# A change to a kernel

A Trainium2 kernel in raw Bass. Each change is traced through the code before it is run; then its result is given, and at the end why.

## The inputs

From the reference program:

~~~python
D_MODEL = 1024
BATCH = 1
SEQ = 1024
DEPTH = 2
DEC_BATCH = 8
DEC_SEQ = 4
PAST_LEN = 4096
PAGE_SIZE = 128
N_MIXERS = 2
N_ATTN_LAYERS = (DEPTH + 1) // 2
N_MLSTM_LAYERS = DEPTH // 2
N_META = 16
EPS = 1e-6
ATT_HEADS = 16
ATT_KV_HEADS = 4
ATT_GROUP = ATT_HEADS // ATT_KV_HEADS
ATT_HEAD_DIM = D_MODEL // ATT_HEADS
WINDOW = 128
ATT_BLOCK = 128
NUM_BUCKETS = 32
MAX_DISTANCE = 128
ML_HEADS = 4
ML_DK = (D_MODEL // 2) // ML_HEADS
ML_DV = D_MODEL // ML_HEADS
ML_CHUNK = 64
GATE_SOFTCAP = 15.0
D_FF = 4 * D_MODEL
kernel_name = "hybrid_swa_sink_mlstm_decoder_step"
~~~

The reference program's inputs, by name, type and shape:

~~~text
x_prompt: float32 [1, 1024, 1024]
x_sample: float32 [8, 4, 1024]
cache_k: float32 [1, 8, 128, 4, 64]
cache_v: float32 [1, 8, 128, 4, 64]
state_C: float32 [1, 8, 4, 128, 256]
state_n: float32 [1, 8, 4, 128]
state_m: float32 [1, 8, 4]
meta_tokens: float32 [16, 1024]
rel_table: float32 [32, 16]
norm_mix: float32 [2, 1024]
norm_mlp: float32 [2, 1024]
attn_w_qkv: float32 [1, 1024, 1536]
attn_q_norm: float32 [1, 64]
attn_k_norm: float32 [1, 64]
attn_sinks: float32 [1, 16]
attn_w_o: float32 [1, 1024, 1024]
mlstm_w_in: float32 [1, 1024, 3072]
mlstm_w_gate: float32 [1, 1024, 8]
mlstm_b_gate: float32 [1, 8]
mlstm_out_norm: float32 [1, 1024]
mlstm_w_out: float32 [1, 1024, 1024]
mlp_w_up: float32 [2, 1024, 4096]
mlp_w_down: float32 [2, 4096, 1024]
~~~

## The kernel

This version passes the check below. Parts that the changes do not touch are left out, as marked.

~~~python
from contextlib import ExitStack
import numpy as np
import concourse.bass as bass
from concourse import mybir
F32 = mybir.dt.float32
F32R = mybir.dt.float32r
ACT = mybir.ActivationFunctionType
ALU = mybir.AluOpType
AX = mybir.AxisListType.X
P = 128
D = 1024
KC = D // P
SEQ, META, NB, NS = 1024, 16, 8, 4
SAMPLE = NB * NS
BLK = 128
NBLK = SEQ // BLK
COL_S = SEQ
COL_M = SEQ + SAMPLE
T = SEQ + SAMPLE + META
TG = 358
TP = 3 * TG
TG1 = COL_M // 3
# ... lines 23 to 26 left out
MH, DK, DV = 4, 128, 256
VH = DV + 1
# ... lines 29 to 36 left out
U_IN = U_MLP0 + 8
U_OUT = U_IN + 24
# ... lines 39 to 45 left out
def outs_through(u):
    if u < U_MLP0:
        return u + 1
    if u < U_IN:
        return N_MLP0 + 2 * (u - U_MLP0) - 6
    if u < U_OUT:
        return N_IN + 1 + (u - U_IN) + 1
# ... lines 53 to 55 left out
def is_down(u):
    return U_MLP0 + 4 <= u < U_IN or U_MLP1 + 4 <= u < U_END
# ... lines 58 to 83 left out
def shape_constants():
    c = {}
    c["ident"] = np.eye(P, dtype=np.float32)
# ... lines 87 to 109 left out
def scan_constant():
    keep = np.ones((MH, TP), np.float32)
    keep[:, 0:SEQ:BLK] = 0.0
    keep[:, COL_S:COL_M:NS] = 0.0
    keep[:, COL_M] = 0.0
# ... lines 115 to 120 left out
CONST_COLS = CONST_AT["head_ones"][0]
CONST_ALL = _n
def build(nc, a, out, scratch):
    with ExitStack() as ctx:
# ... lines 125 to 132 left out
        BUF = 4320
        R5 = R4 + 2 * BUF + 1088
        R6 = R5 + BUF
        RC = R6 + BUF
# ... lines 137 to 139 left out
        def at(name, offset, shape, dt=F32):
            return nc.alloc_sbuf_tensor_at(name, shape, dt, offset=offset)
# ... lines 142 to 175 left out
        at_c = RC + (CONST_COLS * 4 + 31) // 32 * 32
        gains = at("gains", at_c, [P, 5, KC])
        qk_gain = at("qk_gain", at_c + 320, [P, 2])
        gain_rows = at("gain_rows", at_c + 352, [5 * KC, P])
        sinks = at("sinks", at_c + 160, [P, QH])
        nsinks = at("nsinks", at_c + 224, [P, QH])
        eps = at("eps", at_c + 288, [P, 1])
        tokout = [at(f"tokout{i}", at_c + 352 + i * 1024, [P, 256]) for i in range(2)]
        head_ones_r = at("head_ones_r", at_c + 352 + 1024, [P, P], F32R)
        gain_of = (0, 2, 1, 3)
        ident = cst[:, slice(*CONST_AT["ident"])]
        ones = cst[:, slice(*CONST_AT["ones"])]
        head_ones = at("head_ones", at_c + 352 + 512, [P, P])[:, :]
        ps = ctx.enter_context(nc.psum_tensor("ps", [P, 8, 512], F32))
        ssq = at("ssq", at_c + 352 + 2048 + 384 + 96 + KC * 2 * MH * 4, [P, TILES])
        def grp(ap):
            return ap.rearrange("p (g n) -> p g n", g=3)
        def grp1(ap):
            return ap[:, 0:COL_M].rearrange("p (g n) -> p g n", g=3)
# ... lines 195 to 199 left out
        ident_in, gains_in, const_in = sem("ident_in"), sem("gains_in"), sem("const_in")
# ... lines 201 to 210 left out
        x_saved, x1_saved = sem("x_saved"), sem("x1_saved")
# ... lines 212 to 282 left out
        def pe_unit(pe, u, n, hi, lo, sides=None, first_norm=None, side_at=(2, 4, 6), w=TG):
# ... lines 284 to 286 left out
            for k in range(KC):
                if first_norm is not None:
                    pe.wait_ge(norm_lo, part_base(first_norm) + k + 1)
                if sides and k in side_at:
                    sides(side_at.index(k))
# ... lines 292 to 300 left out
        def norm_cols(m):
            return slice(0, COL_M if m == 3 else TP)
# ... lines 303 to 361 left out
        small = [(head_ones, a["const"][:, CONST_COLS:CONST_ALL])]
        for half in range(2):
            small += [(qk_gain[HD * half:HD * half + HD, 0:1], a["attn_q_norm"].rearrange("a d -> d a")),
                      (qk_gain[HD * half:HD * half + HD, 1:2], a["attn_k_norm"].rearrange("a d -> d a"))]
        for s in range(4):
            gp, ip = divmod(s, 2)
            small += [(sinks[:, 4 * s:4 * s + 4].rearrange("p (a b) -> p a b", a=2),
# ... lines 369 to 378 left out
        def x_save(sp, c0, c1):
# ... lines 380 to 382 left out
            sp.dma_start(scratch["x0"][:, :, t], x[:, :, t]).then_inc(x_saved, 16)
# ... lines 384 to 389 left out
        def turn_x_pe(pe, c):
            x_tile_wait(pe, c)
            n = x_rows(c)
            for half in range(2):
# ... lines 394 to 396 left out
                for f in range(4):
                    last = nc.tensor.transpose(ps[:, turn_banks[c][half], f * P:f * P + n],
                                               tok(c)[:, (4 * half + f) * P:(4 * half + f + 1) * P], ident[0:n, 0:n])
# ... lines 400 to 421 left out
        def diag_pool(pool):
            for c in range(TILES):
# ... lines 424 to 433 left out
                nc.gpsimd.tensor_tensor(diag[0:n, c * P:c * P + n], ident[0:n, 0:n],
# ... lines 435 to 450 left out
        def first_group_pe(pe, u, g, sides=None, between=None):
# ... lines 452 to 454 left out
            for k in range(KC):
                if u == 0:
                    pe.wait_ge(norm_hi, KC * g + k + 1)
                if sides:
                    sides(k)
# ... lines 460 to 473 left out
        def gains_pe(pe):
            pe.wait_ge(gains_in, 48)
            nc.tensor.transpose(ps[:, 3, 0:5 * KC], gain_rows[:, :], ident[0:5 * KC, 0:5 * KC]
# ... lines 477 to 553 left out
        def first_units_dve(dve):
# ... lines 555 to 574 left out
            dve.wait_ge(const_in, 16 * len(small))
# ... lines 576 to 582 left out
            dve.wait_ge(x_saved, 32)
# ... lines 584 to 621 left out
        def side_bank(s):
            return 4 if s >= 3 * (V_LAST - 1) else 6 + s % 2
        def qkv_side_pe(pe, u, g):
# ... lines 625 to 630 left out
            if u >= V_UNITS:
                pe.wait_ge(head_lo, u - V_UNITS + 1)
                o = ps[:, side_bank(s), 0:TG]
# ... lines 634 to 636 left out
            else:
                pe.wait_ge(out_free, u + 1)
                src = vT
                for t in range(4 * g, min(4 * g + 4, TILES)):
                    n = x_rows(t)
                    last = nc.tensor.transpose(ps[0:n, side_bank(s), (t % 4) * P:(t % 4) * P + P],
                                               src[:, t * P:t * P + n], ident)
# ... lines 644 to 651 left out
        def qkv_side_act(act, u, groups=range(3)):
            for g in groups:
# ... lines 654 to 659 left out
                nc.scalar.activation(head_rstd[:, g, :], ps[:, side_bank(3 * u + g), 0:TG], ACT.Ln,
# ... lines 661 to 664 left out
        def qkv_act(act):
            for u in range(1, 12):
# ... lines 667 to 671 left out
                if u == V_UNITS:
                    act.wait_ge(const_in, 16 * len(small))
# ... lines 674 to 680 left out
        def qkv_side_dve(dve, u, groups=range(3)):
            for g in groups:
# ... lines 683 to 689 left out
                else:
                    dve.wait_ge(vt_ready, 3 * u + g + 1)
                    if u == 0 and g == 0:
                        dve.wait_ge(x_saved, 32)
                        dve.wait_ge(norm_hi, 3 * KC)
                    n, tiles = (P, 4) if g < 2 else (LAST, 1)
                    nc.vector.tensor_copy(
                        v_tok[0:n, 4 * g:4 * g + tiles, u * P:(u + 1) * P],
                        ps[0:n, side_bank(3 * u + g), :].rearrange("p (t n) -> p t n", t=4)[:, 0:tiles, :]
# ... lines 699 to 722 left out
        def turns_pe(pe, n):
            bank = 6 + n % 2
            if V_TURNS <= n < CACHE_TURNS:
                t0 = 2 * (n - V_TURNS)
                for i, t in enumerate(range(t0, min(t0 + 2, TILES))):
                    nr = x_rows(t)
                    nc.tensor.transpose(ps[0:nr, bank, 2 * BLK + P * i:2 * BLK + P * i + P], vT[:, t * P:t * P + nr],
                                        ident)
            elif CACHE_TURNS <= n < CACHE_TURNS + 2:
                t, nr = cache_src[n - CACHE_TURNS]
                for gp in range(2):
                    nc.tensor.transpose(ps[0:nr, bank, 2 * BLK + P * gp:2 * BLK + P * gp + P],
                                        kn[:, gp, t * P:t * P + nr], ident)
# ... lines 736 to 780 left out
        def line_write(sp):
            sp.wait_ge(line_c, 1)
            sp.dma_start(scratch["line"][:, 0:COPIES, :], line[:, :].unsqueeze(1).to_broadcast([QH, COPIES, LINE])
                         ).then_inc(line_out, 16)
        def bias_read(sp):
            sp.wait_ge(line_out, 16)
            sp.wait_ge(x_saved, 32)
# ... lines 788 to 801 left out
        at_s = at_c + 352 + 2048
# ... lines 803 to 819 left out
        def block_of(n):
            step, b = divmod(n, TILES)
            if b == 0:
                return (COL_M, META), (0, None, 0), BLK, BLK + META, step
            col = BLK * (b - 1)
            if b == 1:
                return (col, BLK), (COL_M, None, META), BLK - META, 2 * BLK, step
# ... lines 827 to 847 left out
        def att_transpose_pe(pe, n):
# ... lines 849 to 852 left out
            for k in range(4):
                bank = 4 + k // 2
                for part, (c0, nk) in enumerate(((k0, npk), (BLK, nq))):
                    if nk:
                        o = ps[0:nk, bank, (k % 2) * 2 * BLK + part * BLK:][:, 0:nq]
                        last = nc.tensor.transpose(o, prob_of(n, slice(0, nq), k, slice(c0, c0 + nk)),
                                                   ident[0:nq, 0:nq])
# ... lines 860 to 969 left out
        def att_scale_pool(pool, n):
# ... lines 971 to 974 left out
            nc.gpsimd.tensor_tensor(pr, pr, stat[0:nq, b3, 4, :].unsqueeze(2).to_broadcast([nq, 4, k1 - k0]),
# ... lines 976 to 1065 left out
        small += [(s_sink[64 * half:64 * half + 64, 0:1],
# ... lines 1067 to 1081 left out
        def spread_dve(dve):
# ... lines 1083 to 1087 left out
            for gp in range(2):
                for par in range(2):
# ... lines 1090 to 1092 left out
                    src = q[rows, 4 * gp:4 * gp + 4, COL_S:COL_M].rearrange("p c (b i) -> p b c i", i=NS)
                    nc.vector.tensor_copy(dst, src).then_inc(q_spread, 1)
        def turn_k_pe(pe, j):
# ... lines 1096 to 1100 left out
            for i in range(4):
                b = 4 * (j % 2) + i
                last = nc.tensor.transpose(ps[:, j % 2, P * i:P * i + P],
                                           k_raw[:, b, P * (j // 2):P * (j // 2) + P], ident)
# ... lines 1105 to 1113 left out
        def sample_bias_pool(pool):
# ... lines 1115 to 1117 left out
            nc.gpsimd.tensor_copy(sb_new[:, :, 0:WIN], s_bias[:, 0:WIN].unsqueeze(1).to_broadcast([P, 4, WIN])
# ... lines 1119 to 1125 left out
        def sample_scores_pe(pe):
# ... lines 1127 to 1129 left out
            for t in range(4):
                for c, ncol, keys in ((0, WIN, lambda gp, b: kcT[:, gp, b, :]),
                                      (WIN, SAMPLE, lambda gp, b: kn[:, gp, COL_S:COL_M])):
# ... lines 1133 to 1156 left out
        def sample_scale_dve(dve):
# ... lines 1158 to 1162 left out
            nc.vector.tensor_tensor(s_prob[:, :, :], s_prob[:, :, :],
                                    s_stat[:, 5, :].unsqueeze(2).to_broadcast([P, 4, SK]), ALU.mult
                                    ).then_inc(ss_dve, 1)
        def sample_turn_pe(pe):
            pe.wait_ge(ss_dve, 8)
            for t in range(4):
                nc.tensor.transpose(ps[:, 7, P * t:P * t + P], s_prob[:, t, 0:WIN], ident)
            for t in range(4):
                last = nc.tensor.transpose(ps[0:SAMPLE, 6, P * t:P * t + P], s_prob[:, t, WIN:SK], ident)
# ... lines 1172 to 1192 left out
        def sample_o(gp, par):
            rows = slice(HD * par, HD * par + HD)
            src = ps[rows, 6, 256 * gp:256 * gp + 256].rearrange("p (b h c i) -> p b h c i", b=NB, h=2, i=NS)
            hi, lo = (o[rows, 4 * gp:4 * gp + 4, COL_S:COL_M].rearrange("p c (b i) -> p b c i", i=NS)
# ... lines 1197 to 1270 left out
        def mlp_cols(layer):
            return (slice(0, T), TG, grp) if layer == 0 else (slice(0, COL_M), TG1, grp1)
        def half_cols(layer):
            return (T if layer == 0 else COL_M) // 2
# ... lines 1275 to 1785 left out
        stage = at("stage", R6, [P, TP])
        qk = at("qk", R3, [P, KC, TP])
        v = at("v", R0, [P, TILES, MH, VH])
# ... lines 1789 to 1800 left out
        sw_s = at("sw_s", R4 + 4096, [P, SAMPLE])
        cst_ = at("c_state", R4 + BUF, [P, MH, VH])
        n0_rows = at("n0_rows", R4 + 2048, [NB * MH, P])
        y_tok = at("y_tok", R2 + 2048, [P, MH, DV])
        y_g = at("y_g", R2 + 6144, [P, KC, P])
        qz = at("qz", R2 + 10240, [P, MH, NB, SAMPLE])
        y_s = at("y_s", R2 + 14336, [P, DV])
        y_gs = at("y_gs", R2 + 15360, [P, KC, SAMPLE])
        c0_a = at("c0_a", R2 + 21536, [P, 3, MH, VH])
        c0_b = at("c0_b", R0 + 2 * MH * VH * 4, [P, NB - 3, MH, VH])
        kb = [at(f"kb{i}", (at_c + 352 + 1152, R4 + 2 * BUF)[i], [P, 2, P], F32R) for i in range(2)]
        k_f = at("k_f", R0, [P, MH, P])
        v_f = at("v_f", R0 + 2048, [P, MH, VH])
        k_hl = at("k_hl", R0 + 32928, [P, MH, P], F32R)
        v_hl = at("v_hl", R0 + 28800, [P, MH, VH + 1], F32R)
        own_batch = at("own_batch", at_c + 3200, [P, NB])
        k_weight = at("k_weight", at_c + 3232, [P, 1])
        k_f_junk = at("k_f_junk", at_c + 3264, [P, NB])
        n_rows = at("n_rows", R0 + 34368 + 1024, [NB * MH + MH, P])
        n_cols = at("n_cols", R0 + 34368 + 1536, [P, NB * MH + MH])
        colv = at("colv", at_c + 352, [P, TILES, 2 * MH])
        mlast = at("mlast", at_c + 352 + 288, [P, MH])
        wk0 = at("wk0", at_c + 352 + 320, [P, MH])
        a_sb = at("a_sb", at_c + 352 + 352, [P, 2, MH])
        yst = at("yst", at_c + 352 + 384, [P, 5, MH])
# ... lines 1826 to 1832 stand in the diff
        bg15 = at("bg15", at_g + 32, [2 * MH, 1])
        causal = cst[:, slice(*CONST_AT["causal"])]
        own_causal = cst[:, slice(*CONST_AT["own_causal"])]
        small += [(bgate[:, :], a["mlstm_b_gate"].rearrange("l g -> g l")),
                  (wg_raw[:, :, :], a["mlstm_w_gate"][0].rearrange("(k p) n -> p k n", p=P))]
        wg_gained, f_moved = sem("wg_gained"), sem("f_moved")
        keep_in, gate_dve, gate_act = sem("keep_in"), sem("gate_dve"), sem("gate_act")
        vt2_ready, v2_taken, og_done, og_out = (sem(s) for s in
            ("vt2_ready", "v2_taken", "og_done", "og_out"))
        og_in = [sem(f"og_in{i}") for i in range(4)]
        o_sig = sem("o_sig")
        v_ones = sem("v_ones")
        cols_in, cols_ready, rows_out, mlast_in, wk0_ready = (sem(s) for s in (
            "cols_in", "cols_ready", "rows_out", "mlast_in", "wk0_ready"))
        bc_in = [sem("bc_in0"), sem("bc_in1")]
        (bc_free, kT_ready, st_ready, dm_ready, decay_ready, sw_ready, kts_ready, qs_ready, num_ready, dd_step,
         sq_ready, z_ready, ln_z, r_ready, ytok_ready, yT_ready, y_ready, yhi_ready, ylo_ready,
         cup_ready, c_new) = (sem(s) for s in (
             "bc_free", "kT_ready", "st_ready", "dm_ready", "decay_ready", "sw_ready", "kts_ready", "qs_ready",
             "num_ready", "dd_step", "sq_ready", "z_ready", "ln_z", "r_ready", "ytok_ready", "yT_ready", "y_ready",
             "yhi_ready", "ylo_ready", "cup_ready", "c_new"))
        (s_in, s_mm, s_masked, s_decay, s_prep, s_n0, qz_ready, c0_in, s_num, s_sq, s_max, s_z, s_ln, s_r, s_y,
         s_turned, s_gated, s_hi, s_lo) = (sem(s) for s in (
             "s_in", "s_mm", "s_masked", "s_decay", "s_prep", "s_n0", "qz_ready", "c0_in", "s_num", "s_sq", "s_max",
# ... lines 1857 to 1860 left out
        sk_step, sk_out, sk_in, sk_hi, sk_lo = den_done, line_out, const_in, ss_exp, ss_dve
# ... lines 1862 to 1906 left out
        def gates_dve2(dve):
# ... lines 1908 to 1917 left out
            do(nc.vector.memset(m_prev[:, COL_M:T], 0.0))
# ... lines 1919 to 1926 left out
            do(nc.vector.memset(jump[:, COL_S:COL_M:NS], NEG))
            do(nc.vector.tensor_copy(u_s[:, :], rows_u[0:MH, COL_S:COL_M]))
            do(nc.vector.tensor_tensor(u_s[:, 0:SAMPLE:NS], u_s[:, 0:SAMPLE:NS], m0[:, :], ALU.max))
            do(nc.vector.tensor_tensor_scan(m_rel[:, COL_M:T], jump[:, COL_M:T], rows_u[0:MH, COL_M:T], 0.0,
# ... lines 1931 to 1933 left out
            do(nc.vector.tensor_tensor_scan(m_rel[:, COL_S:COL_M], jump[:, COL_S:COL_M], u_s[:, :], 0.0,
# ... lines 1935 to 1937 left out
            do(nc.vector.tensor_copy(m_prev[:, BLK:SEQ].rearrange("p (c n) -> p c n", n=BLK),
                                     m_abs[:, BLK - 1:SEQ - 1:BLK].unsqueeze(2).to_broadcast([MH, NBLK - 1, BLK])))
            do(nc.vector.tensor_copy(m_prev[:, COL_S:COL_M].rearrange("p (b n) -> p b n", n=NS),
                                     m0[:, :].unsqueeze(2).to_broadcast([MH, NB, NS])))
# ... lines 1942 to 1952 left out
        def gates_out(pool):
# ... lines 1954 to 1956 left out
            pool.dma_start(out[11][0].rearrange("b h -> h b"), m_abs[:, COL_S + NS - 1:COL_M:NS],
# ... lines 1958 to 1964 left out
        def mlast_load(sp):
            sp.wait_ge(rows_out, 64)
            sp.wait_ge(out_ready, N_IN + 1)
            sp.dma_start(mlast[SAMPLE:LAST, :].unsqueeze(2), line_src(T - 1, [[0, META], [TP, MH], [1, 1]]),
                         allow_slow_non_contiguous=True).then_inc(mlast_in, 16)
        def s_loads(sp):
# ... lines 1971 to 1973 left out
            sp.dma_start(sc[:, 0:1], line_src(2 * MH * TP + COL_S, cols), allow_slow_non_contiguous=True
                         ).then_inc(s_in, 16)
            sp.dma_start(sc[:, 1:2], line_src(3 * MH * TP + COL_S, cols), allow_slow_non_contiguous=True
                         ).then_inc(s_in, 16)
            sp.dma_start(dec_s[:, :], line_src(COL_S, [[TP, MH], [0, SAMPLE], [1, SAMPLE]])).then_inc(s_in, 16)
            sp.dma_start(w_s[:, :, :], line_src(MH * TP + COL_S, [[0, P], [TP, MH], [1, SAMPLE]])
# ... lines 1980 to 1987 left out
                pool.wait_ge(og_out, 16 * (KC - 1))
            elif c == 4:
                pool.wait_ge(out_ready, N_OUT)
            if c > 2 and c != 4:
                pool.wait_ge(bc_free, c - 2)
            pool.dma_start(bc_of(c), line_src(BLK * (c - 1), [[0, P], [TP, 2 * MH], [1, BLK]])
                         ).then_inc(bc_in[(c + 1) % 2], 16)
        def bc_wait(eng, c):
            eng.wait_ge(bc_in[(c + 1) % 2], 16 * ((c + 1) // 2))
        def cols_load(sp, tiles):
            sp.wait_ge(rows_out, 64)
            sp.wait_ge(out_ready, N_IN + 1)
            for t in tiles:
                n = x_rows(t)
                sp.dma_start(colv[0:n, t, :].unsqueeze(2), line_src(2 * MH * TP + t * P, [[1, n], [TP, 2 * MH], [1, 1]]),
                             allow_slow_non_contiguous=True).then_inc(cols_in, 16)
        def cols_dve(dve):
            dve.wait_ge(cols_in, 16 * TILES)
            floor2 = colv[:, 0:NBLK, MH:2 * MH]
            nc.vector.tensor_tensor(floor2, floor2, floor2, ALU.mult).then_inc(cols_ready, 1)
        def in_side_pe(pe, vc, g):
            s = 3 * vc + g
# ... lines 2010 to 2026 stand in the diff
            for h in range(MH):
                nc.tensor.matmul(ps[32 * h:32 * h + 32, 7, 0:P], qk[:, MH + h, COL_S:COL_M], ident,
                                 start=True, stop=True)
            for h in range(MH):
                nc.tensor.matmul(ps[32 * h:32 * h + 32, 7, P:P + SAMPLE], qk[:, MH + h, COL_S:COL_M],
# ... lines 2032 to 2037 stand in the diff
            nc.vector.tensor_tensor(dec_s[:, :], dec_s[:, :], own_causal, ALU.add).then_inc(s_masked, 1)
        def s_decay_act(act):
            act.wait_ge(s_masked, 1)
            nc.scalar.activation(dec_s[:, :], dec_s[:, :], ACT.Exp, bias=sc[:, 0:1]).then_inc(s_decay, 1)
        def s_prep_dve(dve):
            dve.wait_ge(s_mm, 1)
            dve.wait_ge(s_decay, 1)
            nc.vector.tensor_scalar(own_batch[:, :], own_causal[:, NS - 1:SAMPLE:NS], 0.0, None, ALU.is_ge
                                    ).then_inc(sk_step, 1)
            dve.wait_ge(sk_step, SK_STEP + 1)
            nc.vector.tensor_tensor_reduce(out=k_f_junk[:, :], in0=dec_s[:, NS - 1:SAMPLE:NS], in1=own_batch[:, :],
                                           scale=1.0, scalar=0.0, op0=ALU.mult, op1=ALU.add,
                                           accum_out=k_weight[:, 0:1]).then_inc(sk_step, 1)
            dve.wait_ge(sk_step, SK_STEP + 2)
            nc.vector.tensor_scalar(k_s[:, :], ps[:, 7, 0:P], k_weight[:, 0:1], None, ALU.mult)
            nc.vector.tensor_copy(n_s[:, :], ps[:, 7, 256:256 + NB * MH])
# ... lines 2054 to 2060 stand in the diff
                    sides = lambda g: s_prep_pe(pe) if g == 2 else None
                pe_unit(pe, U_IN + c, N_IN + 1 + c, h_hi, h_lo, sides, first_norm=2 if c == 0 else None,
                        w=TG if MH <= c < 16 else TG1)
        def in_side_dve(dve, vc):
            if vc == 0:
                dve.wait_ge(gate_act, 4)
# ... lines 2067 to 2073 stand in the diff
                n, tiles = (P, 4) if g < 2 else (LAST, 1)
                nc.vector.tensor_copy(
# ... lines 2076 to 2084 stand in the diff
                if c == 0:
                    gates_act1(act)
                if c == 1:
                    gates_act2(act)
                if c == 8:
                    s_decay_act(act)
                if c == 23:
                    act.preload_act_table_set("natural_log_exp_and_others")
                    wk0_act(act)
                    decay_act(act, 1)
                if c >= 16:
                    act.wait_ge(out_free, N_IN + c + 2)
                    o = stage[:, 0:COL_M] if c < 23 else og[:, KC - 1, 0:COL_M]
                    nc.scalar.activation(o, o, ACT.Sigmoid).then_inc(o_sig, 1)
        def in_dve(dve):
            for c in range(24):
                n = N_IN + 1 + c
                split_lo_static(dve, U_IN + c + AHEAD)
                if c == 20:
                    cols_dve(dve)
                if c == 7:
                    s_mask_dve(dve)
# ... lines 2107 to 2121 left out
                elif c < 16:
                    times_rstd(grp(stage[:, :]), n)
                else:
                    times_rstd(grp1(stage[:, :] if c < 23 else og[:, KC - 1, :]), n, w=TG1)
# ... lines 2126 to 2128 left out
                if 16 <= c < 23:
                    oc = c - 16
                    dve.wait_ge(o_sig, oc + 1)
                    nc.vector.tensor_scalar(stage[:, 0:COL_M], stage[:, 0:COL_M], gains[:, 4, oc:oc + 1], None, ALU.mult
                                            ).then_inc(og_done, 1)
        def og_pool(pool):
            for oc in range(KC - 1):
                pool.wait_ge(og_done, oc + 1)
                if oc:
                    pool.wait_ge(og_out, 16 * oc)
                pool.dma_start(scratch["og"][:, oc, 0:COL_M], stage[:, 0:COL_M]).then_inc(og_out, 16)
        OG_PARTS = (slice(0, BLK), slice(BLK, SEQ // 2), slice(SEQ // 2, SEQ), slice(COL_S, COL_M))
        def og_load(sp):
            sp.wait_ge(out_ready, N_OUT)
            sp.wait_ge(og_out, 16 * (KC - 1))
            for i, cols in enumerate(OG_PARTS):
                sp.dma_start(og[:, 0:KC - 1, cols], scratch["og"][:, 0:KC - 1, cols]).then_inc(og_in[i], 16)
        def last_og_dve(dve):
            dve.wait_ge(o_sig, KC)
            last = og[:, KC - 1, 0:COL_M]
            nc.vector.tensor_scalar(last, last, gains[:, 4, KC - 1:KC], None, ALU.mult).then_inc(og_done, 1)
        def chunk_of(c):
            return (COL_M, META) if c == 0 else (BLK * (c - 1), BLK)
        def hview(bank, n, rows=P):
            return ps[0:rows, bank, 0:MH * n].rearrange("p (h n) -> p h n", h=MH)
        def keys_pe(pe, c):
            if c:
                pe.wait_ge(kts_ready, c)
                if c == 1:
# ... lines 2158 to 2164 stand in the diff
            last.then_inc(kT_ready, 1)
        def scores_pe(pe, c):
            cs = slice(BLK * (c - 1), BLK * c)
            if c > 1:
                pe.wait_ge(sw_ready, c - 1)
            for h in range(MH):
                last = nc.tensor.matmul(ps[:, 7, P * h:P * h + P], qk[:, MH + h, cs], qk[:, h, cs],
                                        start=True, stop=True)
            last.then_inc(st_ready, 1)
        def first_keys_pe(pe, g):
            if g == 0:
                keys_pe(pe, 0)
            elif g == 1:
                scores_pe(pe, 1)
            else:
                states_pe(pe, 0)
        def heads_of(c):
            return (3, 0, 1, 2) if c == 1 else (0, 1, 2, 3)
        def outputs_pe(pe, c):
            pe.wait_ge(qs_ready, c)
            if c > 1:
                pe.wait_ge(ytok_ready, c - 1)
            for h in heads_of(c):
# ... lines 2188 to 2192 left out
                nc.tensor.matmul(ps[:, h, 0:VH], qk[:, h, BLK * (c - 1):BLK * c], cst_[:, h, :],
# ... lines 2194 to 2196 left out
                nc.tensor.matmul(ps[:, h, 0:VH], sw[:, h, :], v[:, c - 1, h, :], start=False, stop=True
# ... lines 2198 to 2200 left out
        def states_pe(pe, c):
# ... lines 2202 to 2205 left out
            for h in range(MH):
                if c:
                    pe.wait_ge(c_new, 4 * c + h - 1)
                nc.tensor.matmul(ps[:, state_bank(c, h), 0:VH], kts[rows, h, :], v[rows, t, h, :],
                                 start=True, stop=True).then_inc(cup_ready, 1)
        def turn_pe(pe, c):
            pe.wait_ge(ytok_ready, c)
            for f in range(KC):
                last = nc.tensor.transpose(ps[:, 2 + f // 4, P * (f % 4):P * (f % 4) + P],
                                           y_tok[:, f // 2, P * (f % 2):P * (f % 2) + P], ident)
# ... lines 2216 to 2228 left out
        def dm_pool(pool, c):
# ... lines 2230 to 2234 left out
            nc.gpsimd.tensor_tensor(dm[:, :, :], causal.unsqueeze(1).to_broadcast([P, MH, P]),
# ... lines 2236 to 2245 left out
        def qz_pool(pool):
            nc.gpsimd.memset(qz[:, :, :, :], 0.0).then_inc(qz_ready, 1)
            pool.wait_ge(qz_ready, 1)
            for b in range(NB):
                bs = slice(NS * b, NS * b + NS)
                last = nc.gpsimd.tensor_tensor(qz[:, :, b, bs], qk[:, 0:MH, COL_S + NS * b:COL_S + NS * b + NS],
# ... lines 2252 to 2274 left out
        def keys_dve(dve, c):
# ... lines 2276 to 2279 left out
            else:
                dve.wait_ge(wk0_ready, 1)
                rows, wk = slice(SAMPLE, LAST), wk0[SAMPLE:LAST, :].unsqueeze(2)
# ... lines 2283 to 2285 left out
        def states_dve(dve, c, heads=range(MH)):
            if c:
                dve.wait_ge(bc_free, c)
            for h in heads:
                dve.wait_ge(cup_ready, 4 * c + h + 1)
                if c == 0:
                    ins = nc.vector.tensor_copy(cst_[:, h, :], ps[:, state_bank(c, h), 0:VH])
                else:
                    dve.wait_ge(c_new, 4 * c - 3 + h)
                    ins = nc.vector.scalar_tensor_tensor(out=cst_[:, h, :], in0=cst_[:, h, :],
                                                         scalar=a_sb[:, c % 2, h:h + 1],
                                                         in1=ps[:, state_bank(c, h), 0:VH],
# ... lines 2298 to 2319 left out
            nc.vector.tensor_tensor(y_g[:, :, :], ps[:, 2:4, :].rearrange("p b (f n) -> p (b f) n", f=4),
                                    og[:, :, BLK * (c - 1):BLK * c], ALU.mult).then_inc(y_ready, 1)
        def y_lo_dve(dve, c):
            cs = slice(BLK * (c - 1), BLK * c)
            dve.wait_ge(yhi_ready, c)
            nc.vector.tensor_tensor(y_lo[:, :, cs], y_g[:, :, :], y_hi[:, :, cs].bitcast(F32), ALU.subtract
                                    ).then_inc(ylo_ready, 1)
        def chunks_dve(dve):
            keys_dve(dve, 1)
            last_og_dve(dve)
            nc.vector.tensor_copy(c0_a[:, :, :, DV:VH], n_s[:, 0:3 * MH].rearrange("p (b h a) -> p b h a", b=3, a=1)
                                  ).then_inc(s_n0, 1)
            for c in range(1, TILES):
                root_dve(dve, c)
                states_dve(dve, c, (0, 1))
                if c < NBLK:
                    scores_dve(dve, c + 1)
                else:
                    nc.vector.tensor_copy(c0_b[:, :, :, DV:VH], n_s[:, 3 * MH:].rearrange(
                        "p (b h a) -> p b h a", b=NB - 3, a=1)).then_inc(s_n0, 1)
                states_dve(dve, c, (2, 3))
                if c < NBLK:
# ... lines 2342 to 2354 stand in the diff
            act.wait_ge(mlast_in, 16)
            for h in range(MH):
                last = nc.scalar.activation(wk0[SAMPLE:LAST, h:h + 1], mlast[SAMPLE:LAST, h:h + 1], ACT.Exp,
                                            bias=colv[SAMPLE:LAST, NBLK, h:h + 1])
            last.then_inc(wk0_ready, 1)
        def decay_act(act, c):
            act.wait_ge(dm_ready, c)
            if c > 1:
                act.wait_ge(sw_ready, c - 1)
                act.wait_ge(kts_ready, c)
            for h in range(MH):
                last = nc.scalar.activation(decay[:, h, :], dm[:, h, :], ACT.Exp, bias=colv[:, c - 1, h:h + 1])
            last.then_inc(decay_ready, 1)
        def squares_act(act, c):
            if c > 1:
                act.wait_ge(z_ready, c - 1)
                act.wait_ge(yT_ready, c - 1)
            for i, h in enumerate(heads_of(c)):
                act.wait_ge(num_ready, 4 * (c - 1) + i + 1)
                nc.scalar.activation(y_tok[:, h, :], ps[:, h, 0:DV], ACT.Square, scale=DV ** -0.5,
                                     accum_out=yst[:, 2, h:h + 1])
            nc.scalar.activation(yst[:, 0, :], ps[:, 0:MH, DV], ACT.Square).then_inc(sq_ready, 1)
        def root_act(act, c):
            act.wait_ge(z_ready, c)
            nc.scalar.activation(yst[:, 3, :], yst[:, 3, :], ACT.Ln).then_inc(ln_z, 1)
            act.wait_ge(ln_z, c)
            nc.scalar.activation(yst[:, 4, :], yst[:, 3, :], ACT.Exp, scale=-0.5).then_inc(r_ready, 1)
        def y_tok_act(act, c):
            act.wait_ge(r_ready, c)
            for h in range(MH):
                last = nc.scalar.activation(y_tok[:, h, :], ps[:, h, 0:DV], ACT.Copy, scale=yst[:, 4, h:h + 1])
            last.then_inc(ytok_ready, 1)
        def y_hi_act(act, c):
            act.wait_ge(y_ready, c)
            nc.scalar.activation(y_hi[:, :, BLK * (c - 1):BLK * c], y_g[:, :, :], ACT.Copy).then_inc(yhi_ready, 1)
        def chunks_act(act):
            for c in range(1, TILES):
                squares_act(act, c)
                if c == 1:
                    decay_act(act, 2)
                root_act(act, c)
                y_tok_act(act, c)
                if c + 2 < TILES:
                    decay_act(act, c + 2)
# ... lines 2399 to 2407 stand in the diff
        def c0_of(b):
            return c0_a[:, b, :, :] if b < 3 else c0_b[:, b - 3, :, :]
        def state_c(t, b):
            return t[0, b].rearrange("h k v -> k h v")
        def c0_load(sp):
            for b in range(NB):
                if b >= 3:
                    sp.wait_ge(cup_ready, 4 * (b + 1))
                sp.dma_start(c0_of(b)[:, :, 0:DV], state_c(a["state_C"], b)).then_inc(c0_in, 16)
                if b == 3:
                    stack_sample_sp(sp)
            sp.wait_ge(c_new, 4 * TILES)
# ... lines 2420 to 2430 stand in the diff
            for b in range(NB):
                for h in range(MH):
                    last = nc.tensor.matmul(ps[32 * h:32 * h + 32, 7, 0:VH], qz[:, h, b, :], c0_of(b)[:, h, :],
                                            start=False, stop=b == NB - 1)
            last.then_inc(s_num, 1)
        def s_out_act(act):
            act.wait_ge(s_num, 1)
            nc.scalar.activation(y_s[:, :], ps[:, 7, 0:DV], ACT.Square, scale=DV ** -0.5, accum_out=sc[:, 3:4])
            nc.scalar.activation(sc[:, 2:3], ps[:, 7, DV:VH], ACT.Square).then_inc(s_sq, 1)
            act.wait_ge(s_z, 1)
            nc.scalar.activation(sc[:, 5:6], sc[:, 5:6], ACT.Ln).then_inc(s_ln, 1)
            act.wait_ge(s_ln, 1)
            nc.scalar.activation(sc[:, 6:7], sc[:, 5:6], ACT.Exp, scale=-0.5).then_inc(s_r, 1)
            act.wait_ge(s_r, 1)
            nc.scalar.activation(y_s[:, :], ps[:, 7, 0:DV], ACT.Copy, scale=sc[:, 6:7]).then_inc(s_y, 1)
        def s_root_dve(dve):
            dve.wait_ge(s_sq, 1)
            dve.wait_ge(s_masked, 1)
            nc.vector.tensor_tensor(sc[:, 4:5], sc[:, 2:3], sc[:, 1:2], ALU.max).then_inc(s_max, 1)
            dve.wait_ge(s_max, 1)
            nc.vector.scalar_tensor_tensor(out=sc[:, 5:6], in0=sc[:, 4:5], scalar=EPS, in1=sc[:, 3:4],
                                           op0=ALU.mult, op1=ALU.add).then_inc(s_z, 1)
        def s_turn_pe(pe):
            pe.wait_ge(s_y, 1)
            for half in range(2):
                last = nc.tensor.transpose(ps[:, 6, P * half:P * half + P], y_s[:, P * half:P * half + P], ident)
            last.then_inc(s_turned, 1)
        def s_gate_dve(dve):
            dve.wait_ge(s_turned, 1)
            dve.wait_ge(og_in[3], 16)
            nc.vector.tensor_tensor(y_gs[:, :, :].rearrange("p (h a) t -> p h a t", a=2),
                                    ps[:, 6, 0:2 * P].rearrange("p (a h t) -> p h a t", a=2, h=MH),
                                    og[:, :, SC].rearrange("p (h a) t -> p h a t", a=2), ALU.mult
                                    ).then_inc(s_gated, 1)
            dve.wait_ge(s_hi, 1)
            nc.vector.tensor_tensor(y_lo[:, :, SC], y_gs[:, :, :], y_hi[:, :, SC].bitcast(F32), ALU.subtract
                                    ).then_inc(s_lo, 1)
        def s_hi_act(act):
            act.wait_ge(s_gated, 1)
            nc.scalar.activation(y_hi[:, :, SC], y_gs[:, :, :], ACT.Copy).then_inc(s_hi, 1)
        KW_AT = 2 * BLK * BLK
        def stack_sample_sp(sp):
# ... lines 2473 to 2479 stand in the diff
            for c in range(4):
                sp.dma_start(k_f[32 * c:32 * c + 32, :, :], line_src(KW_AT, [[P, SAMPLE], [P * SAMPLE, MH], [1, P]])
                             ).then_inc(sk_in, 16)
        def stack_k_act(act):
            act.wait_ge(sk_in, 16 * len(small) + 16 * 8)
            nc.scalar.activation(k_hl[:, :, :], k_f[:, :, :], ACT.Copy).then_inc(sk_hi, 1)
        def stack_v_act(act):
            act.wait_ge(cup_ready, 4 * TILES)
            nc.scalar.activation(v_hl[:, :, 0:VH], v_f[:, :, :], ACT.Copy).then_inc(sk_hi, 1)
        def stack_k_dve(dve):
            dve.wait_ge(sk_hi, SK_HI + 1)
            low = slice(2 * SAMPLE, P)
            nc.vector.tensor_tensor(k_hl[low, :, :], k_f[low, :, :], k_hl[low, :, :].bitcast(F32), ALU.subtract
                                    ).then_inc(sk_lo, 1)
        def stack_v_dve(dve):
            dve.wait_ge(sk_hi, SK_HI + 2)
            nc.vector.memset(v_hl[:, :, VH:VH + 1].bitcast(F32), 0.0)
            for r in (SAMPLE, 3 * SAMPLE):
                low = slice(r, r + SAMPLE)
                nc.vector.tensor_tensor(v_hl[low, :, 0:VH], v_f[low, :, :], v_hl[low, :, 0:VH].bitcast(F32),
                                        ALU.subtract).then_inc(sk_lo, 1)
        def kb_pool(pool):
            pool.wait_ge(sk_lo, SK_LO + 1)
            pool.wait_ge(s_num, 1)
            for i, b in enumerate(UPDATES):
                for pair in range(2):
                    if i >= 1:
                        pool.wait_ge(sm_cup, 4 * (i - 1) + 2 * pair + 2)
                    nc.gpsimd.tensor_tensor(kb[pair][:, :, :], k_hl[:, 2 * pair:2 * pair + 2, :].bitcast(F32),
                                            own_batch[:, b:b + 1].unsqueeze(2).to_broadcast([P, 2, P]), ALU.mult
                                            ).then_inc(sm_kb, 1)
        def update_pe(pe, i, pair):
# ... lines 2512 to 2516 left out
            for h in (2 * pair, 2 * pair + 1):
                nc.tensor.matmul(ps[:, 6 + h % 2, 0:VH + 1], kb[pair][:, h % 2, :], v_hl[:, h, :],
                                 start=True, stop=True).then_inc(sm_cup, 1)
        def update_dve(dve, i):
            b = UPDATES[i]
            c0b = c0_of(b)
            for h in range(MH):
                dve.wait_ge(sm_cup, 4 * i + h + 1)
                nc.vector.scalar_tensor_tensor(out=c0b[:, h, :], in0=c0b[:, h, :],
                                               scalar=w_s[:, h, NS * b + NS - 1:NS * b + NS],
                                               in1=ps[:, 6 + h % 2, 0:VH], op0=ALU.mult, op1=ALU.add
                                               ).then_inc(sm_c, 1)
            dve.wait_ge(sm_c, 4 * i + 4)
            nc.vector.tensor_copy(n_cols[:, MH * b:MH * b + MH].unsqueeze(2), c0b[:, :, DV:VH]).then_inc(sm_n, 1)
        def c0_store(sp, j):
            for i in (2 * j, 2 * j + 1):
                sp.wait_ge(sm_c, 4 * i + 4)
                sp.dma_start(state_c(out[9], UPDATES[i]), c0_of(UPDATES[i])[:, :, 0:DV]).then_inc(c0_out[j], 16)
        def x2_load_f(sp, f):
# ... lines 2536 to 2539 left out
            sp.dma_start(x2[:, f, 0:COL_M], scratch["x1"][:, f, 0:COL_M]).then_inc(x2_in[f], 16)
# ... lines 2541 to 2545 left out
        def n_pe(pe):
            pe.wait_ge(sm_n, NB)
            nc.tensor.transpose(ps[0:NB * MH + MH, 6, 0:P], n_cols[:, :], ident).then_inc(n_t, 1)
# ... lines 2549 to 2558 left out
        def out_pe(pe):
# ... lines 2560 to 2569 left out
            for c in range(1, KC):
                sides, at_k = None, (2, 4, 6)
                if c < 5:
                    sides = lambda g, c=c: update_pe(pe, 2 * (c - 1) + g // 2, g % 2)
                    at_k = (1, 3, 5, 7)
                if c == 6:
                    sides = lambda g: n_pe(pe) if g == 0 else None
                pe_unit(pe, U_OUT + c, N_OUT + c, y_hi, y_lo, sides, side_at=at_k, w=TG1)
# ... lines 2578 to 2625 left out
        def token_cols(t):
            return slice(t * P, t * P + P) if t < NBLK else slice(COL_M - P, COL_M)
# ... lines 2628 to 2639 left out
        def y_turn_pe(pe, i):
            y_free(pe, i)
            if i < Y_HALF:
                for n, t in enumerate(pair_tiles(i)):
                    for f in range(2):
                        last = nc.tensor.transpose(ps[:, y_bank(i), 256 * n + P * f:256 * n + P * f + P],
                                                   x2[:, 6 + f, token_cols(t)], ident)
            elif i < Y_PAIR:
# ... lines 2648 to 2651 left out
                for f in range(4):
                    last = nc.tensor.transpose(ps[0:n, y_bank(i), P * f:P * f + P], x2[:, f, t * P:t * P + n], ident)
            else:
                if i == Y_PAIR:
                    pe.wait_ge(out_free, Y_OUTS)
                for n, t in enumerate(pair_tiles(i - Y_PAIR)):
                    r = x_rows(t)
                    for f in range(2):
                        last = nc.tensor.transpose(ps[0:r, y_bank(i), 256 * n + P * f:256 * n + P * f + P],
                                                   x2[:, 4 + f, t * P:t * P + r], ident)
# ... lines 2662 to 2756 left out
        def _(sp):
            load_x(sp)
            for r in range(U_MLP0 // 2):
# ... lines 2760 to 2763 left out
                if r == 1:
                    x_save(sp, 0, 6)
                    for dst, src in small:
                        sp.dma_start(dst, src, allow_slow_non_contiguous=True).then_inc(const_in, 16)
                    x_save(sp, 6, TILES)
                if r == 2:
                    line_write(sp)
                if r == 3:
                    bias_read(sp)
                if r == U_MLP0 // 2 - 2:
                    sample_loads(sp)
                    caches_v(sp)
                    caches_k(sp)
                    reload_x(sp)
            mlp_sp(sp, 0, U_MLP0)
            for r in range(U_IN // 2, U_MLP1 // 2):
                sp.wait_ge(w_lo_ready, 2 * r - 2)
                if r < U_OUT // 2:
                    load_cols(sp, a["mlstm_w_in"][0], r, 256 * (r - U_IN // 2))
                else:
                    load_cols(sp, a["mlstm_w_out"][0], r, 256 * (r - U_OUT // 2))
                if 5 <= r - U_IN // 2 < 8:
                    cols_load(sp, range(3 * (r - U_IN // 2 - 5), 3 * (r - U_IN // 2 - 5) + 3))
# ... lines 2787 to 2792 stand in the diff
                    x2_load(sp)
                if r == U_OUT // 2 + 2:
                    c0_store(sp, 0)
                if r == U_OUT // 2 + 3:
                    c0_store(sp, 1)
                    c0_store(sp, 2)
                    x2_load_f(sp, 5)
                    c0_store(sp, 3)
                    x2_load_f(sp, 6)
                    x2_load_f(sp, 7)
            mlp_sp(sp, 1, U_MLP1)
            y_store(sp)
        @block.gpsimd
        def _(pool):
            nc.gpsimd.memset(rel_ext[BUCKETS:BUCKETS + 1, :], 1.0).then_inc(rel_one, 1)
            pool.wait_ge(rel_one, 1)
            nc.gpsimd.memset(diag[:, NBLK * P:TP], 0.0).then_inc(rel_one, 1)
            bias_pool(pool)
            diag_pool(pool)
            for n in range(NG + 1):
                if n:
                    att_den_pool(pool, n - 1)
# ... lines 2815 to 2856 left out
        def _(dve):
# ... lines 2858 to 2865 left out
            nc.vector.tensor_tensor(wg_raw[:, :, :], wg_raw[:, :, :],
                                    gains[:, gain_of[2], :].unsqueeze(2).to_broadcast([P, KC, 2 * MH]), ALU.mult
# ... lines 2868 to 2894 left out
_OUTS = [(1, SEQ, D), (NB, NS, D),
         (1, 1, WIN, KH, HD), (1, 1, WIN, KH, HD), (1, NB, WIN, KH, HD), (1, NB, WIN, KH, HD),
         (1, 1, MH, DK, DV), (1, 1, MH, DK), (1, 1, MH),
         (1, NB, MH, DK, DV), (1, NB, MH, DK), (1, NB, MH)]
# ... lines 2899 to 2919 left out
~~~

## The check

Each version is built for the chip and then run in the instruction-level simulator with its race detector on. The run must end, and the outputs must be finite and agree with the reference within bounds. A version can fail by a data race, a semaphore race, a deadlock, NaN or inf, wrong values, a read of memory that it has not written, or a refusal by the build. The simulator fills memory that was never written with NaN and refuses most reads of bytes that still belong to an earlier tile.

## Change 1, to the kernel above

~~~diff
--- before.py
+++ after.py
@@ -1826,7 +1826,8 @@
         sc = at("sc", at_c + 352 + 480, [P, 8])
         dec_s = at("dec_s", at_c + 352 + 512, [P, SAMPLE])
         w_s = at("w_s", at_c + 352 + 640, [P, MH, SAMPLE])
-        v_s = at("v_s", at_c + 352 + 1152, [P, VH])
+        sw_0 = at("sw_0", at_c + 352 + 1152, [SAMPLE, MH, SAMPLE])
+        sw_moved = x_saved
         k_s = at("k_s", at_c + 352 + 2208, [P, P])
         n_s = at("n_s", at_c + 160, [P, NB * MH])
         bgate = at("bgate", at_g, [2 * MH, 1])
@@ -2010,17 +2011,16 @@
             if s == 1:
                 pe.wait_ge(s_prep, 1)
             if s >= 2:
-                pe.wait_ge(v2_taken, 4 * ((s - 2) // 3) + ((s - 2) % 3 + 1 if (s - 2) % 3 < 2 else 4))
+                pe.wait_ge(v2_taken, s - 1)
             pe.wait_ge(out_free, N_IN + 1 + 8 + vc + 1)
             for t in range(4 * g, min(4 * g + 4, TILES)):
                 n = x_rows(t)
                 last = nc.tensor.transpose(ps[0:n, side_bank(s), (t % 4) * P:(t % 4) * P + P],
                                            stage[:, t * P:t * P + n], ident)
-            if g == 2:
-                h32 = 32 * (vc // 2)
-                last = nc.tensor.matmul(ps[h32:h32 + SAMPLE, side_bank(s), P:2 * P], stage[:, COL_S:COL_M], ident,
-                                        start=True, stop=True)
             last.then_inc(vt2_ready, 1)
+        def in_sides_pe(pe, vc, at):
+            for g in ((0, 1), (), (2,))[at]:
+                in_side_pe(pe, vc, g)
         def s_prep_pe(pe):
             pe.wait_ge(out_free, N_IN + 1 + 8)
             pe.wait_ge(s_in, 16 * 5)
@@ -2032,6 +2032,10 @@
                                  qk[:, h, COL_S:COL_M], start=True, stop=True)
             nc.tensor.transpose(ps[:, 7, 256:256 + NB * MH], n0_rows[:, :], ident[0:NB * MH, 0:NB * MH]
                                 ).then_inc(s_mm, 1)
+        def sw_move(sp):
+            sp.wait_ge(s_prep, 1)
+            for h in range(MH):
+                sp.dma_start(sw_0[:, h, :], sw_s[32 * h:32 * h + SAMPLE, :]).then_inc(sw_moved, 16)
         def s_mask_dve(dve):
             dve.wait_ge(s_in, 16 * 5)
             nc.vector.tensor_tensor(sc[:, 1:2], sc[:, 1:2], sc[:, 1:2], ALU.mult)
@@ -2054,7 +2058,7 @@
             nc.vector.tensor_tensor(sw_s[:, :], ps[:, 7, P:P + SAMPLE], dec_s[:, :], ALU.mult).then_inc(s_prep, 1)
         def in_pe(pe):
             for c in range(24):
-                sides = (lambda g, c=c: in_side_pe(pe, c - 9, g)) if 9 <= c < 17 else None
+                sides = (lambda g, c=c: in_sides_pe(pe, c - 9, g)) if 9 <= c < 17 else None
                 if c == 23:
                     sides = lambda g: first_keys_pe(pe, g)
                 if c == 8:
@@ -2067,7 +2071,6 @@
                 dve.wait_ge(stored, 16 * 2)
                 nc.vector.memset(v[SAMPLE:64, NBLK, :, :], 0.0).then_inc(v_ones, 1)
                 dve.wait_ge(v_ones, 1)
-                nc.vector.memset(v_s[:, DV:VH], 1.0)
                 nc.vector.memset(v[:, :, :, DV:VH], 1.0)
             for g in range(3):
                 dve.wait_ge(vt2_ready, 3 * vc + g + 1)
@@ -2076,9 +2079,6 @@
                     v[0:n, 4 * g:4 * g + tiles, vc // 2, P * (vc % 2):P * (vc % 2) + P],
                     ps[0:n, side_bank(3 * vc + g), :].rearrange("p (t n) -> p t n", t=4)[:, 0:tiles, :]
                 ).then_inc(v2_taken, 1)
-            h32 = slice(32 * (vc // 2), 32 * (vc // 2) + SAMPLE)
-            nc.vector.tensor_copy(v_s[h32, P * (vc % 2):P * (vc % 2) + P],
-                                  ps[h32, side_bank(3 * vc + 2), P:2 * P]).then_inc(v2_taken, 1)
         def in_act(act):
             for c in range(24):
                 split_hi_static(act, U_IN + c + AHEAD)
@@ -2158,7 +2158,7 @@
                     pe.wait_ge(c_new, 4)
                 cs, n = slice(BLK * (c - 1), BLK * c), BLK
             else:
-                pe.wait_ge(v2_taken, 32)
+                pe.wait_ge(v2_taken, 24)
                 cs, n = slice(COL_S, T), LAST
             for h in range(MH):
                 last = nc.tensor.transpose(ps[0:n, 6, P * h:P * h + P], qk[:, MH + h, cs], ident)
@@ -2342,13 +2342,13 @@
                     keys_dve(dve, c + 1)
                 else:
                     dve.wait_ge(c_new, 4 * TILES)
-                    nc.vector.tensor_copy(n_cols[:, NB * MH:].unsqueeze(2), cst_[:, :, DV:VH])
                     s_root_dve(dve)
                 y_gate_dve(dve, c)
                 y_lo_dve(dve, c)
-                if c == NBLK - 1:
-                    stack_k_dve(dve)
             s_gate_dve(dve)
+            stack_k_dve(dve)
+            dve.wait_ge(sk_in, 16 * len(small) + 16 * 8)
+            nc.vector.tensor_copy(n_cols[:, NB * MH:].unsqueeze(2), cst_[:, :, DV:VH])
             stack_v_dve(dve)
         def wk0_act(act):
             act.wait_ge(cols_in, 16 * TILES)
@@ -2399,9 +2399,8 @@
                 if c == NBLK:
                     s_out_act(act)
                 y_hi_act(act, c)
-                if c == NBLK - 1:
-                    stack_k_act(act)
             s_hi_act(act)
+            stack_k_act(act)
             stack_v_act(act)
         SC = slice(COL_S, COL_M)
         UPDATES = (3, 4, 5, 6, 0, 1, 2, 7)
@@ -2420,11 +2419,11 @@
             sp.dma_start(state_c(out[6], 0), cst_[:, :, 0:DV]).then_inc(c_out, 16)
         def s_num_pe(pe):
             pe.wait_ge(sw_ready, NBLK)
-            pe.wait_ge(s_prep, 1)
-            pe.wait_ge(v2_taken, 32)
+            pe.wait_ge(sw_moved, 32 + 16 * MH)
+            pe.wait_ge(v2_taken, 24)
             for h in range(MH):
                 r = slice(32 * h, 32 * h + 32)
-                nc.tensor.matmul(ps[r, 7, 0:VH], sw_s[r, :], v_s[r, :], start=True, stop=False)
+                nc.tensor.matmul(ps[r, 7, 0:VH], sw_0[:, h, :], v[0:SAMPLE, NBLK, h, :], start=True, stop=False)
             pe.wait_ge(qz_ready, 2)
             pe.wait_ge(s_n0, 2)
             pe.wait_ge(c0_in, 16 * NB)
@@ -2473,7 +2472,7 @@
             sp.wait_ge(s_prep, 1)
             sp.dma_start(line_src(KW_AT, [[P, P], [1, P]]), k_s[:, :]).then_inc(sk_out, 16)
             sp.wait_ge(cup_ready, 12)
-            sp.wait_ge(v2_taken, 32)
+            sp.wait_ge(v2_taken, 24)
             for c in range(4):
                 sp.dma_start(v_f[32 * c:32 * c + 32, :, :], v[0:SAMPLE, NBLK, :, :]).then_inc(sk_in, 16)
             sp.wait_ge(sk_out, SK_OUT + 16)
@@ -2787,6 +2786,8 @@
                 if r == U_IN // 2 + 4:
                     mlast_load(sp)
                     s_loads(sp)
+                if r == U_IN // 2 + 7:
+                    sw_move(sp)
                 if r == U_OUT // 2 + 1:
                     og_load(sp)
                     c0_load(sp)
~~~

### Trace

1. The hunks in order:
 - `v_s` goes. `sw_0` ([32, 4, 32]) takes its offset, and `sw_moved` aliases `x_saved`.
 - `in_side_pe`: the `v2_taken` wait becomes `s - 1` and the extra matmul into columns P:2P goes. `in_sides_pe` regroups the sides as (0, 1), (), (2).
 - `sw_move` is added: four DMAs from `sw_s` to `sw_0`.
 - `in_pe` calls `in_sides_pe`.
 - `in_side_dve` loses the `v_s` memset and copy, with one increment per vc.
 - `keys_pe`, `s_num_pe` and `stack_sample_sp` wait for 24 instead of 32.
 - `chunks_dve` moves `stack_k_dve` and the `n_cols` copy behind `s_gate_dve`.
 - `chunks_act` moves `stack_k_act` behind `s_hi_act`.
 - `s_num_pe` reads `sw_0` and `v[0:SAMPLE, NBLK, h, :]`.
 - SP calls `sw_move` at r = U_IN//2 + 7.

2. Space. `sw_0` spans at_c+1504 to at_c+2016 (4·32·4 = 512 B). `w_s` ends at 352+640+512 = 1504, and `k_s` starts at 2560. `kb[0]` starts at the same 1504 and is written by `kb_pool`, which waits `s_num` 1. That increment sits on the last matmul of `s_num_pe`, behind the `sw_0` reads. `head_ones_r` (1376 to 1888) belongs to the attention phase. `sw_move` waits `s_prep`, which follows `s_mm` on PE, and matmuls complete in order, so PE's older reads are over. No overlap is open here.

3. `v2_taken` counts. `in_side_dve` now increments once per g, so 3 per vc and 24 in all for vc 0 to 7. At s=2 the wait is 1 (s=0 taken), at s=3 it is 2 (s=1), at s=23 it is 22 (s=21). The old formula named the same event: for s=4, s-2=2 gave 0+4, the last of vc 0. The three final waits at 24 match the total.

4. Can issuing g=0 and g=1 together stall PE? At c=9, k=2: s=0, then s=1 waits `s_prep`. That needs `s_mm` and `s_decay`, both fed from unit 8, and no group finished later in unit 9; PE already stopped for it in the middle of unit 9. At vc=3, s=10 waits for 9, which is all of vc 2, signalled by PE in the previous unit. At vc=7, s=22 waits for 21, likewise. Banks 6 and 7 alternate where `side_bank` gives 6 + s%2. The value of `V_LAST` is left out, but the event waited for per s is unchanged. No cycle appears.

5. `sw_move` on SP. It runs after the r = U_IN//2+7 load, which covers units 14 and 15. `s_prep` needs `s_in` 80 (r = U_IN//2+4) and the unit 8 work on PE, ACT and DVE. DVE at c=8 splits unit 8+AHEAD, already loaded for any AHEAD up to 7; the constant is left out. SP then waits for something that needs none of its later loads, as far as the printed lines show.

6. Semaphore `x_saved`. Two `x_save` calls bring it to 32; four DMAs of 16 bring it to 96. `s_num_pe` waits 32 + 64 = 96, the full sum, so no partial DMA count can meet it; the Trainium skill's DMA page says only the full count shows that the data landed. Could an old wait at 32 be met by a new increment? Those waits are in `first_units_dve`, `bias_read` and `qkv_side_dve`, all passed before `s_prep` can fire, and 32 is reached before any new increment.

7. The moved data. `sw_s` row 32h+i is key i of head h, and the columns are queries. `sw_0[i, h, :]` receives row 32h+i. `v` tile 8 comes from `stage` columns 1024 to 1071: rows 0 to 31 are the sample tokens, in the same order that `v_s` held them. Head vc//2 and half vc%2 agree, and column DV is 1.0 from the memset of `v[:, :, :, DV:VH]`. Both operands start at partition 0 and the output at 32h, with 257 columns in bank 7. The tensor engine page takes the row tile from the operands and the column tile from the output, so this is legal. Each head starts its own quadrant, so `start=True` clears no other head's bits. The values agree.

8. Is `v` tile 8 still alive at `s_num`? One tile is 4112 B, so tile 8 is R0+32896 to R0+37008. `k_hl` is 32928 to 34976, inside it. `v_hl` is 28800 to 32928, overlapping 32 B. `n_cols` is 35904 to 36048, inside it. All three would have been hit at their old places. Now `stack_k_act` follows `s_hi_act`, which waits `s_gated`, which follows `s_turned`, `s_y`, and ACT's wait on `s_num`. `stack_v_act` follows it. The `n_cols` copy comes after `s_gate_dve`, whose `s_turned` wait also lies past `s_num`. All three writers are behind the matmuls.

9. Another reader of tile 8 is the `v_f` DMA. ACT waits `sk_in` at 16·len(small)+128 before writing `k_hl`, and DVE waits the same before the `n_cols` copy. Eight DMAs make that 128. `c0_b` ends at R0+28784, short of tile 8; `n_rows` (35392 to 35904) is written after `n_t`.

10. Does the move deadlock? `s_num` needs `sw_ready`, `s_n0` 2 (DVE in c=8, before `s_root_dve`), and `c0_in` 128, which needs `cup_ready` up to 32. None needs `stack_k`. `stack_sample_sp` waits `s_prep`, `cup_ready` and `v2_taken` only. The `sk_hi` and `sk_lo` order stays k, then v. `kb_pool` already needed `s_num`. The chain runs forward.

11. `sw_s` is now read by DMA. A later writer ordered behind `s_num` is also behind `sw_moved`, since PE waits for it first. `cst_` is read later than before by the `n_cols` copy. It spans R4+4320 to R4+8432, and `kb[1]` starts at R4+8640, clear of it. Later writers of that region are left out. The copy still precedes DVE's `update_dve` work and its `sm_n` increments, which `n_pe` awaits.

12. Weighing. The riskiest new access is the late matmul read of `v` tile 8, over bytes that `k_hl`, `v_hl` and `n_cols` reuse. The moved calls close it through `s_gated` and `s_turned`, with the `sk_in` wait for the DMA. Counts 24 and 96 match their producers. What stays open is only the unseen reuse of `cst_`. The forecast is that the version passes.

Verdict before the run: it passes the check (chance of passing: 86 in 100).

### Result

The version passed the check. It also gave the right result on a Trainium2 chip.

## Why change 1 passed

A near version failed with a data race:

~~~text
RaceCondition: Single-core race (core 0)
WRITE(n_cols_172) without proper synchronization with prior op READ(v_139) that updates const_in to 272, but this WRITE only waited on const_in >= 208. The prior op is SDMA packets on HWDGE queue of SP (qSPDynamicHW) engines 0,1,2,3,4,5,6,7,8,9,10,11,12,13,14,15 (#208 on engine 0).
Prior Instruction I-492 :  SP DMACopy out=[dt.float32@v_f_165_set+98688:[[1028, 32], [1, 1028]]] in=[dt.float32@v_139_set+8224:[[9252, 32], [1, 1028]]] queue=qSPDynamicHW mode=Copy oob_is_err=True cce_op=AluOpType.bypass single_packet=False ant_dge_precooked=False  update:S[const_in]+=16
[cut]
~~~

From that version to this one:

~~~diff
--- before.py
+++ after.py
@@ -2343,5 +2343,4 @@
                 else:
                     dve.wait_ge(c_new, 4 * TILES)
-                    nc.vector.tensor_copy(n_cols[:, NB * MH:].unsqueeze(2), cst_[:, :, DV:VH])
                     s_root_dve(dve)
                 y_gate_dve(dve, c)
@@ -2349,4 +2348,6 @@
             s_gate_dve(dve)
             stack_k_dve(dve)
+            dve.wait_ge(sk_in, 16 * len(small) + 16 * 8)
+            nc.vector.tensor_copy(n_cols[:, NB * MH:].unsqueeze(2), cst_[:, :, DV:VH])
             stack_v_dve(dve)
         def wk0_act(act):
~~~

The place most easily broken is tile 8 of `v`, R0+32896 to R0+37008. After this change it feeds both the `v_f` DMAs and the `s_num_pe` matmuls. `n_cols` lies inside it: the copy's columns 32 to 35 are R0+36032 to R0+36048, in head 3's part.

In the near version the copy stood before `s_root_dve(dve)`. The message names it against I-492. Its output offset 98688 is 96·1028, so it is the fourth `v_f` DMA. It raises `const_in`, which is `sk_in`, to 272, while DVE had only waited for 208. As 272 − 64 = 208, `16 * len(small)` is 208.

The passing version puts the copy behind `stack_k_dve(dve)` and `dve.wait_ge(sk_in, 16 * len(small) + 16 * 8)`, that is 336, which includes all four reads. It also follows `s_gate_dve`, whose `s_turned` wait lies past `s_num`. The near copy preceded `s_root_dve`, so it was likely unordered with the matmul reads too; the message does not name that pair.

Before the change, `stack_k_dve` at `c == NBLK - 1` protected the copy through `sk_hi`, which ACT raises after its full `sk_in` wait. Whether the explicit wait is needed beside the moved `stack_k_dve` is not run.

The rule, from the message: let a write wait, itself or through another engine that has waited (as through `sk_hi` before the change), for the semaphore value that the prior DMA read produces. The DMA skill page agrees that only the full increment shows completion.

The trace in hindsight. The forecast was right. Steps 8 and 9 decided it: tile 8's bytes, its writers behind `s_num`, and the `sk_in` wait for the `v_f` reads.

Step 8 is false in "All three would have been hit at their old places": `v_hl`'s writers, `stack_v_act` and `stack_v_dve`, already stood after `s_hi_act` and `s_gate_dve`, so only `k_hl` and `n_cols` were exposed. Step 10 is false in "waits `s_prep`, `cup_ready` and `v2_taken` only": the code also has `sp.wait_ge(sk_out, SK_OUT + 16)`, met by SP's own DMA.

Steps 4, 5, 9 and 11 rested partly on left-out lines: the `s_prep_dve` call, AHEAD, the `n_rows` write, and later writers of `cst_`. The pass settles these for the simulator, and the chip run gave the right result.

To carry over. When a consumer of a buffer moves later, list every tensor placed over its bytes, small ones such as `n_cols` included. Check that each writer waits for all readers, DMA reads by their full semaphore count, especially where a moved call had carried that wait.
